# A change to a kernel

A Trainium2 kernel in raw Bass. Each change is traced through the code before it is run; then its result is given, and at the end why.

## The inputs

From the reference program:

~~~python
D_MODEL = 1024
BATCH = 1
SEQ = 1024
DEPTH = 2
DEC_BATCH = 8
DEC_SEQ = 8
PAST_LEN = 8192
PAGE_SIZE = 128
N_EVEN = (DEPTH + 1) // 2
N_ODD = DEPTH // 2
HG_HEADS = 4
HG_KDIM = 128
HG_VDIM = D_MODEL // 2 // HG_HEADS
HG_QDIM = HG_HEADS * HG_KDIM
HG_WIDTH = HG_HEADS * HG_VDIM
MLA_HEADS = 4
QK_NOPE = 128
QK_ROPE = 64
V_HEAD = 128
Q_LORA = 384
KV_LORA = 256
LAT_DIM = KV_LORA + QK_ROPE
MLA_WIDTH = MLA_HEADS * V_HEAD
MLA_SCALE = (QK_NOPE + QK_ROPE) ** -0.5
ROPE_THETA = 10000.0
Q_BLOCK = 128
NEG_BIG = -1e30
TINY = 1e-30
GLA_HEADS = 4
GLA_KEY = D_MODEL // 2
GLA_VAL = D_MODEL
GLA_HK = GLA_KEY // GLA_HEADS
GLA_HV = GLA_VAL // GLA_HEADS
GATE_RANK = 16
GATE_TAU = 16.0
D_FF = 4 * D_MODEL
CHUNK = 64
EPS = 1e-6
EVEN_SPLIT = [HG_QDIM, HG_QDIM, HG_WIDTH, HG_WIDTH, Q_LORA, KV_LORA, QK_ROPE]
EVEN_COLS = sum(EVEN_SPLIT)
ODD_SPLIT = [GLA_KEY, GLA_KEY, GLA_VAL, GLA_VAL, GATE_RANK]
ODD_COLS = sum(ODD_SPLIT)
kernel_name = 'hybrid_hgrn2_mla_gla_decode_step'
~~~

The reference program's inputs, by name, type and shape:

~~~text
x_prompt: float32 [1, 1024, 1024]
x_sample: float32 [8, 8, 1024]
cache_mla: float32 [1, 640, 128, 320]
state_hgrn: float32 [1, 8, 4, 128, 128]
state_gla: float32 [1, 8, 4, 128, 256]
page_table: int32 [8, 64]
norm_mix: float32 [2, 1024]
norm_mlp: float32 [2, 1024]
norm_final: float32 [1024]
w_in_even: float32 [1, 1024, 2752]
lower_bounds: float32 [1, 512]
hgrn_norm: float32 [1, 128]
q_norm: float32 [1, 384]
w_uq: float32 [1, 384, 768]
kv_norm: float32 [1, 256]
w_uk: float32 [1, 4, 256, 128]
w_uv: float32 [1, 4, 256, 128]
w_out_even: float32 [1, 1024, 1024]
w_in_odd: float32 [1, 1024, 3088]
w_alpha2: float32 [1, 16, 512]
b_alpha: float32 [1, 512]
gla_norm: float32 [1, 256]
w_out_odd: float32 [1, 1024, 1024]
w_up: float32 [2, 1024, 4096]
w_down: float32 [2, 4096, 1024]
~~~

## The kernel

This version passes the check below. Parts that the changes do not touch are left out, as marked.

~~~python
import math
from contextlib import ExitStack
import numpy as np
import concourse.bass as bass
from concourse import mybir
F32 = mybir.dt.float32
F32R = mybir.dt.float32r
I32 = mybir.dt.int32
ACT = mybir.ActivationFunctionType
ALU = mybir.AluOpType
AX = mybir.AxisListType
P = 128
D = 1024
KD = D // P
SEQ = 1024
NB, TS = 8, 8
NS = NB * TS
T = SEQ + NS
HEADS = 4
# ... lines 20 to 24 left out
Q_LORA, KV_LORA, ROPE = 384, 256, 64
LAT = KV_LORA + ROPE
# ... lines 27 to 33 left out
LEVELS = [1, 2, 4, 8, 16, 32, 64]
Z_Q, Z_F, Z_I, Z_G, Z_CQ, Z_CKV, Z_KR = 0, 512, 1024, 1536, 2048, 2432, 2688
# ... lines 36 to 49 left out
    def sb(self, name, shape, dt=F32):
        return self.stack.enter_context(self.nc.sbuf_tensor(f"{self.name}_{name}", shape, dt))
# ... lines 52 to 57 left out
    def sem(self, name):
        self.sems.append(self.nc.alloc_semaphore(f"{self.name}_{name}"))
        return self.sems[-1]
# ... lines 61 to 68 left out
def mm3(pe, out, w_hi, w_lo, x_hi, x_lo, first, last, onto=False):
# ... lines 70 to 81 left out
        K.const_in, K.first_in, K.second_in = (s.carried(n) for n in ("const_in", "first_in", "second_in"))
        K.x_in = [s.carried(f"x_in{k}") for k in range(KD)]
# ... lines 84 to 104 left out
def store_stage(nc, K):
    with Stage(nc, "store") as s:
# ... lines 107 to 110 left out
        weight_in = s.sem("weight_in")
# ... lines 112 to 116 left out
        def rows(tile):
# ... lines 118 to 162 left out
    def __init__(self, s, K, sq, own=None):
        self.K, self.sq, self.own = K, sq, own
# ... lines 165 to 195 left out
        self.K, self.sq = K, sq
# ... lines 197 to 216 left out
        self.views, self.hi_done, self.lo_done = (raw, w_hi, w_lo), hi_done, lo_done
# ... lines 218 to 227 left out
def load_following(sp, K, following, done):
    sp.dma_start(K.first[:].rearrange("p (k n) -> p k n", n=P), following).then_inc(done, 16)
# ... lines 230 to 269 left out
def mlp_stage(nc, K, name, norm, w_up, w_down, following):
    PAIRS, HALF = FF // (2 * P), T // 2
    C = HALF // 2
    N = len(PRODUCTS)
# ... lines 274 to 293 left out
    with Stage(nc, name) as s:
# ... lines 295 to 317 left out
        following_in = s.sem("following_in")
# ... lines 319 to 818 left out
        def _(pe):
# ... lines 820 to 847 left out
            def means():
                pe.wait_ge(last_added, 1)
                for c in (2, 0, 1):
                    t0, tn = Norm.SUMS[c]
                    pe.matmul(mean_bank(c), K.ones[:], K.acc[:, t0:t0 + tn], start=True, stop=True).then_inc(mean_in, 1)
# ... lines 853 to 893 left out
            for v, p in DOWN:
# ... lines 895 to 909 left out
                        pe.wait_ge(alo_pool, len(ON_POOL) * (b - 1) + ON_POOL.index(n) + 1)
                product(i, bank, 2, a_form(b, n)[0:2], p in STARTS)
            pe.wait_ge(added, step_down[UNITS - 2, 4] - STEPS_UP + 1)
            keep_running(pe, K, X[UNITS % 2][:, 0, :], 4)
def even_stage(nc, K, M, following):
    GROUPS = [("q", i) for i in range(HEADS)] + [("cq", i) for i in range(3)] + [("ckv", i) for i in range(2)] + [("kr", 0)]
    GROUPS += [(kind, i) for kind in "fig" for i in range(HEADS)]
    N = len(GROUPS)
    BASE = dict(q=Z_Q, f=Z_F, i=Z_I, g=Z_G, cq=Z_CQ, ckv=Z_CKV, kr=Z_KR)
# ... lines 919 to 925 left out
    with Stage(nc, "even") as s:
# ... lines 927 to 931 left out
        own = SquaresAhead(s, K, sq)
        norm = Norm(s, K, None, own)
# ... lines 934 to 936 left out
        sums = [K.xT[:, 6, :], K.xT[:, 7, :]]
        high, low = split_x(K, 0, x_hi, x_lo)
        raw_in = [s.sem("raw_in0"), s.sem("raw_in1")]
        hi_done, lo_done = s.sem("hi_done"), s.sem("lo_done")
        summed, evacuated = s.sem("summed"), s.sem("evacuated")
        xhi_done, xlo_done = s.sem("xhi_done"), s.sem("xlo_done")
        z_out = M.z_out = [s.carried("z_out0"), s.carried("z_out1")]
        M.z_stored = [16 * len(STORED[i::2]) for i in range(2)]
        following_in, const_in, weight_in = (s.sem(n) for n in ("following_in", "const_in", "weight_in"))
        lat_squared, lat_added, lat_mean, lat_logged, lat_rstd, lat_normed = (s.sem(n) for n in (
            "lat_squared", "lat_added", "lat_mean", "lat_logged", "lat_rstd", "lat_normed"))
        first = FirstWeights(s, K.first, *(v[:, 0].rearrange("p k n -> p (k n)") for v in (w_hi, w_lo)), hi_done, lo_done)
        s.take_over([K.const_in, K.first_in, K.second_in, *K.x_in])
        second = K.acc[:, 0:KD * P].rearrange("p (k n) -> p k n", n=P)
# ... lines 951 to 956 left out
        def _(sp):
# ... lines 958 to 970 left out
            for g in range(2, N + 2):
# ... lines 972 to 974 left out
                if g == 4:
                    for dst, src in ((M.cos, K.c_cos), (M.sin, K.c_sin), (M.rot, K.c_rot), (M.diag, K.c_causal)):
                        sp.dma_start(dst[:], src).then_inc(const_in, 16)
                    sp.dma_start(M.w_uq[:], K.w_uq[0].rearrange("(k p) (h n) -> p k h n", p=P, h=HEADS)).then_inc(const_in, 16)
                    sp.dma_start(M.wuk[:], K.w_uk[0].rearrange("h (k p) n -> p (h k) n", p=P)).then_inc(const_in, 16)
                    for k in range(2):
                        sp.dma_start(M.wuv[:, k, :, :], K.w_uv[0][:, k * P:(k + 1) * P, :].rearrange("h p v -> p h v")
                                     ).then_inc(const_in, 16)
                if g == N:
                    sp.wait_ge(lo_done, (N + 1) // 2 * 2 - 1)
                    load_following(sp, K, following, following_in)
                store(g - 2)
            sp.wait_ge(const_in, 16 * 8)
            sp.wait_ge(following_in, 16)
        @block.scalar
        def _(act):
            def split(g):
                i = g % 2
# ... lines 993 to 999 left out
            def squares(n, name):
                slot, count, _, _ = LATENTS[name]
                for k in range(count):
# ... lines 1003 to 1008 left out
                    act.activation(out, K.xT[:, slot + k, :], ACT.Square).then_inc(lat_squared, 1)
# ... lines 1010 to 1017 left out
            act.wait_ge(K.const_in, 32)
# ... lines 1019 to 1029 left out
            for k in range(KD):
                own.square(act, k)
# ... lines 1032 to 1045 left out
        def _(dve):
# ... lines 1047 to 1055 left out
            for k in range(1, KD):
                own.add(dve, k)
# ... lines 1058 to 1076 left out
            def normalise(n, name):
                slot, count, _, weight = LATENTS[name]
                dve.wait_ge(lat_rstd, n + 1)
                dve.wait_ge(weight_in, 48)
# ... lines 1081 to 1095 left out
        def _(pool):
            with nc.allow_non_contiguous_dma(reason="a column of each norm weight, once"):
                pool.dma_start(norm_q[:], K.q_norm[0].rearrange("(k p) -> p k", p=P)).then_inc(weight_in, 16)
                pool.dma_start(norm_kv[:], K.kv_norm[0].rearrange("(k p) -> p k", p=P)).then_inc(weight_in, 16)
                pool.dma_start(M.lb[:, 0, :], K.lower_bounds[0].rearrange("(h p) -> p h", p=P)).then_inc(weight_in, 16)
# ... lines 1101 to 1108 left out
        def _(pe):
            pe.sem_inc(evacuated, 6)
            pe.wait_ge(K.const_in, 32)
# ... lines 1112 to 1140 left out
def latent_stage(nc, K, M):
# ... lines 1142 to 1161 left out
    with Stage(nc, "latent") as s:
# ... lines 1163 to 1174 left out
        hq, logf, hk, sig = (K.xT[:, i, :] for i in (M.HQ, M.LOGF, M.HK, M.SIG))
# ... lines 1176 to 1201 left out
        def _(pe):
# ... lines 1203 to 1245 left out
            for n in range(9):
                b, rows = bank(("rows", n)), (P if n < 8 else NS)
# ... lines 1248 to 1278 left out
        def _(act):
# ... lines 1280 to 1288 left out
            for name, reader in USES:
                if reader == "A":
                    copies(act, copy, name, read_act)
                if name == ("v", 3):
                    act.wait_ge(row_in, 32)
                    act.activation(hk, logf, ACT.Sigmoid, scale=-1.0).then_inc(sig_made, 1)
                    act.wait_ge(sig_made, 1)
                    act.activation(logf, logf, ACT.Sigmoid).then_inc(sig_made, 1)
# ... lines 1297 to 1309 left out
        def _(dve):
# ... lines 1311 to 1333 left out
            def mix_gate():
                dve.wait_ge(sig_made, 2)
                dve.wait_ge(lb_made, 6)
                dve.tensor_scalar(logf, logf, M.lb[:, 4, 0:1], M.lb[:, 3, 0:1], ALU.mult, ALU.add).then_inc(f_mixed, 1)
                dve.wait_ge(f_mixed, 1)
                dve.tensor_scalar(logf, logf, TINY, None, ALU.max).then_inc(f_clamped, 1)
# ... lines 1340 to 1379 left out
def prompt_attention_stage(nc, K, M):
    TILES = [(h, qt) for h in range(HEADS) for qt in (range(8) if h % 2 == 0 else range(7, -1, -1))]
    N = len(TILES)
# ... lines 1383 to 1388 left out
    with Stage(nc, "pattn") as s:
# ... lines 1390 to 1394 left out
        S = [s.ps(f"S{i}", [P, SEQ]) for i in range(2)]
        PT = s.ps("PT", [P, 8, P])
        O = [s.ps(f"O{i}", [P, 512]) for i in range(2)]
        q_swapped = s.sem("q_swapped")
        scored, masked, topped, ntopped = s.sem("scored"), s.sem("masked"), s.sem("topped"), s.sem("ntopped")
# ... lines 1400 to 1408 stand in the diff
        page_in = [s.sem(f"page_in{i}") for i in range(M.AHEAD)]
        block = s.block()
        @block.sync
# ... lines 1412 to 1427 stand in the diff
            pool.wait_ge(table_in, 32)
# ... lines 1429 to 1435 left out
            hq = K.xT[:, M.HQ, :]
            pool.tensor_tensor(hq, hq, K.xT[:, M.SIG, :], ALU.mult).then_inc(q_silu, 1)
# ... lines 1438 to 1442 left out
        def _(dve):
# ... lines 1444 to 1466 left out
            def running_sum():
                logf = K.xT[:, M.LOGF, :]
# ... lines 1469 to 1475 stand in the diff
                if n + 1 < N:
# ... lines 1477 to 1515 left out
        def _(pe):
            def score(n):
# ... lines 1518 to 1526 left out
                own = h % 2
                for c, (k0, kn) in enumerate(chunks):
                    side = own if not wide(n) else c
                    of = slice(ROPE * side, ROPE * side + ROPE)
                    if side == own:
# ... lines 1532 to 1561 left out
                if n:
                    value(n - 1)
            value(N - 1)
            pe.wait_ge(expd, N)
            keep_running(pe, K, S[0], 5)
def even_mix_stage(nc, K, M):
    Q = HEADS * TS
    GR, BL = 4, 4
    STEPS = NB * PAGES // (GR * BL)
    PER = STEPS // NB
    GROUPS = STEPS * GR
# ... lines 1573 to 1582 left out
    C = SEQ // P
    L, LS, UC = len(LEVELS) + 1, 4, 4
    SLOTS = 2 * STEPS // HEADS
    LEAD = 4
# ... lines 1587 to 1589 left out
    def banks_in_order():
        uses = [(("k", 0, u), "D" if u in DVE_UNITS else "A") for u in range(units(0))]
        def of_slot(slot):
            for h in range(HEADS):
                own = slot + LEAD - SLOTS * h
                if own == VALUES_AT:
                    uses.extend((("v", h, g), "A") for g in range(3))
                if own == 9:
                    uses.extend((("d", h, g), "A") for g in range(3))
                if own == 11:
                    uses.append((("U", h, 0), "D"))
                if own == 13:
                    uses.append((("U", h, 1), "D"))
                if own == 17:
# ... lines 1604 to 1624 left out
    with Stage(nc, "mix") as s:
# ... lines 1626 to 1629 left out
        fold, acc, m, den, pn, m_new, den_new = M.fold, M.acc, M.m, M.den, M.pn, M.m_new, M.den_new
# ... lines 1631 to 1635 left out
        hq, logf, hk, hb, soft, q_dec = (K.xT[:, i, :] for i in (M.HQ, M.LOGF, M.HK, M.HB, 4, 5))
        x = [K.xT[:, 6, :], K.xT[:, 7, :]]
# ... lines 1638 to 1640 left out
        vg = s.sb("vg", [P, T])
        k_tok, v_tok = s.sb("k_tok", [P, C + 1, P]), s.sb("v_tok", [P, C + 1, P])
        a = s.sb("a", [P, C + 1, P])
# ... lines 1644 to 1650 stand in the diff
        KB = [s.ps(f"KB{i}", [P, 512]) for i in range(KT)]
        S, O, HB = s.ps("S", [P, 512]), s.ps("O", [P, 512]), s.ps("HB", [P, C, P])
# ... lines 1653 to 1662 left out
        sn_made, sn_masked, sn_topped, nm_made, pn_made = (s.sem(n) for n in (
            "sn_made", "sn_masked", "sn_topped", "nm_made", "pn_made"))
        h_const, h_norm, f_in, q_in, v_in, gate_in, s0_in = (s.sem(n) for n in (
            "h_const", "h_norm", "f_in", "q_in", "v_in", "gate_in", "s0_in"))
        ho_stored, s0_stored, state_stored, row_back = (s.sem(n) for n in ("ho_stored", "s0_stored", "state_stored", "row_back"))
        cleared = s.sem("cleared")
        k_sig, q_sig, f_sig, gate_sigged, f_mixed, f_clamped, k_ready = (s.sem(n) for n in (
            "k_sig", "q_sig", "f_sig", "gate_sigged", "f_mixed", "f_clamped", "k_ready"))
        q_silu, q_ready, logged, clamped, b_made, k_diff, expb_out, k_decay = (s.sem(n) for n in (
            "q_silu", "q_ready", "logged", "clamped", "b_made", "k_diff", "expb_out", "k_decay"))
        q_dec_made, k_dec_made, diffed, decayed, x_made, paired, a_out = (s.sem(n) for n in (
            "q_dec_made", "k_dec_made", "diffed", "decayed", "x_made", "paired", "a_out"))
        s_made, h_valued, h_o_out, rstd_out, own_made, us_out = (s.sem(n) for n in (
            "s_made", "h_valued", "h_o_out", "rstd_out", "own_made", "us_out"))
        gate_made, normed, final, last_made = (s.sem(n) for n in ("gate_made", "normed", "final", "last_made"))
        s.take_over(M.o_stored)
        block = s.block()
        def row(base, h):
            return slice(base + h * P, base + (h + 1) * P)
# ... lines 1682 to 1709 left out
        def _(sp):
# ... lines 1711 to 1713 left out
            def store_s0(h):
                sp.wait_ge(us_out, 2 * h + 2)
                sp.dma_start(K.hgrn_sample[:, h, :, :].rearrange("b k v -> k b v"), s0[:]).then_inc(s0_stored, 16)
            def store_o(h):
# ... lines 1718 to 1724 stand in the diff
                if h:
# ... lines 1726 to 1733 stand in the diff
            def next_query(h):
                sp.wait_ge(x_made, 7 * h + 7)
                sp.wait_ge(paired, L * h + 1)
                sp.wait_ge(q_dec_made, h + 1)
                sp.dma_start(hq, K.z[row(Z_Q, h + 1), :]).then_inc(q_in, 16)
            def store_state(h):
                sp.wait_ge(s_made, C * h + C)
                sp.dma_start(K.hgrn_prompt[h, :, :], state[:, C - 1, :]).then_inc(state_stored, 16)
# ... lines 1742 to 1768 stand in the diff
            for step in range(STEPS):
                slot(2 * step)
                if step + 2 < STEPS:
                    fetch_keys(step + 2)
                slot(2 * step + 1)
            sp.wait_ge(x_made, 7 * HEADS)
            sp.wait_ge(paired, L * HEADS)
            sp.wait_ge(*filled(("d", HEADS - 1, 2)))
            sp.wait_ge(diffed, 7 * HEADS)
            sp.wait_ge(ho_stored, 16 * (HEADS - 1))
            for h in range(HEADS - 1):
                sp.dma_start(K.xT[:, h, :], K.mix[row(0, h), :]).then_inc(row_back, 16)
            for h, free in enumerate((None, None, (h_valued, 2 * HEADS), (gate_made, HEADS))):
                if free is not None:
                    sp.wait_ge(*free)
                sp.dma_start(K.xT[:, 3 + h, 0:SEQ], K.mix[row(4 * P, h), 0:SEQ]).then_inc(row_back, 16)
            store_s0(HEADS - 1)
            sp.wait_ge(state_stored, 16 * HEADS)
            sp.wait_ge(s0_stored, 16 * HEADS)
            sp.wait_ge(row_back, 16 * (2 * HEADS - 1))
        @block.gpsimd
        def _(pool):
            with nc.allow_non_contiguous_dma(reason="norm weights, once"):
                pool.dma_start(w_norm[:], K.hgrn_norm[0].rearrange("(c p) -> p c", p=P)).then_inc(h_norm, 16)
# ... lines 1793 to 1801 left out
            def difference(h, n):
# ... lines 1803 to 1810 left out
                w, d = width(n), LEVELS[n]
# ... lines 1812 to 1815 left out
            def own_values(h):
# ... lines 1817 to 1819 left out
                pool.tensor_tensor(v_own[:], v_tok[0:NS, C:C + 1, :].broadcast_to([NS, NB, P]),
                                   own[:].unsqueeze(2).broadcast_to([NS, NB, P]), ALU.mult).then_inc(own_made, 1)
            def gate_silu(h):
                pool.wait_ge(gate_sigged, h + 1)
                pool.tensor_tensor(vg[:], vg[:], gate_sig, ALU.mult).then_inc(gate_made, 1)
# ... lines 1825 to 1835 left out
            fetch(1)
# ... lines 1837 to 1843 stand in the diff
            for step in range(STEPS):
# ... lines 1845 to 1850 left out
        def _(pe):
# ... lines 1852 to 1895 left out
            def value(step):
# ... lines 1897 to 1901 left out
                for h in range(HEADS):
                    if 2 * (step + 1) == SLOTS * h + 16 - LEAD:
                        pe.wait_ge(h_o_out, h + 1)
                    if h and 2 * (step + 1) == SLOTS * h + 4 - LEAD:
                        pe.wait_ge(a_out, L * h + 1)
                for r in range(BL):
                    for j in range(GR):
                        row = r * (KV_LORA if j in turned_groups(M, step) else LAT)
                        end = pe.matmul(O[j * Q:(j + 1) * Q, 0:KV_LORA], pT[:, place[r], j * Q:(j + 1) * Q],
                                        latents(step, j)[:, row:row + KV_LORA], start=(r == 0), stop=(r == BL - 1))
# ... lines 1912 to 1920 left out
            def level(h, li):
# ... lines 1922 to 1927 left out
                else:
                    pe.wait_ge(x_made, 7 * h + li)
                    pe.wait_ge(a_out, L * h + li)
# ... lines 1931 to 1948 left out
            def head_values(h):
                pe.wait_ge(a_out, L * h + L)
# ... lines 1951 to 1957 left out
                pe.wait_ge(s0_in, 16 * h + 16)
# ... lines 1959 to 1977 left out
            def slot(n):
                for h in range(HEADS):
# ... lines 1980 to 1984 left out
                    if own_slot == VALUES_AT:
                        pe.wait_ge(v_in, 16 * h + 16)
# ... lines 1987 to 2186 left out
        def _(dve):
# ... lines 2188 to 2204 left out
            def gather(step):
# ... lines 2206 to 2208 left out
                if step % PER == 0:
                    dve.tensor_copy(acc[:, b, :], O[:, 0:KV_LORA]).then_inc(gathered, 1)
# ... lines 2211 to 2217 left out
            def mix_gate(h):
                dve.wait_ge(f_sig, h)
                dve.tensor_scalar(logf, logf, lb[:, 4, h:h + 1], lb[:, 3, h:h + 1], ALU.mult, ALU.add).then_inc(f_mixed, 1)
                dve.wait_ge(f_mixed, h)
                dve.tensor_scalar(logf, logf, TINY, None, ALU.max).then_inc(f_clamped, 1)
                dve.wait_ge(k_sig, h)
                dve.tensor_scalar(hk, hk, lb[:, 4, h:h + 1], None, ALU.mult).then_inc(k_ready, 1)
            def running_sum(h):
                dve.wait_ge(logged, h)
                dve.tensor_scalar(logf, logf, 0.0, None, ALU.min).then_inc(clamped, 1)
# ... lines 2228 to 2230 left out
                dve.tensor_tensor_scan(hb, starts[:], logf, 0.0, ALU.mult, ALU.add).then_inc(b_made, 1)
# ... lines 2232 to 2253 left out
            def scale(h, n):
# ... lines 2255 to 2260 left out
                if n >= 2:
                    dve.wait_ge(paired, L * h + n)
# ... lines 2263 to 2266 left out
            def keep(h, li):
                dve.wait_ge(paired, L * h + li + 1)
                if li == 0:
# ... lines 2270 to 2274 left out
                    dve.copy_predicated(a[0:NS, C, 0:NS], levels[0:NS, 0, 0:NS], pair[0]).then_inc(a_out, 1)
# ... lines 2276 to 2278 left out
                dve.wait_ge(a_out, L * h + li)
# ... lines 2280 to 2286 left out
                end.then_inc(a_out, 1)
# ... lines 2288 to 2302 left out
            def sample_states(h):
                dve.wait_ge(h_valued, 2 * h + 2)
                for j in range(2):
                    dve.wait_ge(*filled(("S", h, j)))
                    b = bank_of(("S", h, j))
                    for n in range(4):
                        bi = 4 * j + n
                        end = dve.scalar_tensor_tensor(out=s0[:, bi, :], in0=s0[:, bi, :],
# ... lines 2311 to 2318 left out
            def apply_gate(h):
                dve.wait_ge(gate_made, h + 1)
                dve.wait_ge(normed, h + 1)
                dve.tensor_tensor(ho, ho, vg[:], ALU.mult).then_inc(final, 1)
# ... lines 2323 to 2370 left out
            dve.wait_ge(sn_topped, 1)
            dve.tensor_scalar(nm_new[:], m_new[:], -SCALE, None, ALU.mult).then_inc(nm_made, 1)
            dve.wait_ge(cleared, 1)
            dve.wait_ge(h_norm, 16)
            dve.wait_ge(h_const, 48)
            for n in range(-2 - LEAD, -LEAD):
                slot(n)
            for n in range(-LEAD, 0):
                slot(n)
# ... lines 2380 to 2392 left out
def odd_stage(nc, K, G, following):
# ... lines 2394 to 2397 left out
    N = len(GROUPS)
# ... lines 2399 to 2402 left out
    GATE_COLS, QUARTERS = 32, 4
    ZB, DB = 6, 4
    FORMS = len(LEVELS) + 2
    K_DEC, Q_DEC = len(LEVELS), len(LEVELS) + 1
    LS = 4
# ... lines 2408 to 2426 left out
    with Stage(nc, "odd") as s:
# ... lines 2428 to 2436 left out
        rstd, a1 = norm.rstd, K.acc
# ... lines 2438 to 2441 left out
        hi_done, lo_done = s.sem("hi_done"), s.sem("lo_done")
# ... lines 2443 to 2453 left out
        following_in, cleared = s.sem("following_in"), s.sem("cleared")
        first = FirstWeights(s, K.first, *(v[:, 0].rearrange("p k n -> p (k n)") for v in (w_hi, w_lo)), hi_done, lo_done)
# ... lines 2456 to 2469 left out
        def _(sp):
# ... lines 2471 to 2484 left out
            def load_scan():
# ... lines 2486 to 2494 left out
                sp.dma_start(G.levels, K.c_levels).then_inc(scan_in, 16)
            load(1)
            sp.dma_start(K.x_save, K.xT[:]).then_inc(scan_in, 16)
            sp.dma_start(G.own[:], K.c_own).then_inc(scan_in, 16)
            sp.wait_ge(cleared, 2)
# ... lines 2500 to 2503 left out
            sp.dma_start(starts[:], K.c_starts).then_inc(starts_in, 16)
# ... lines 2505 to 2520 left out
            sp.wait_ge(following_in, 16)
        @block.scalar
        def _(act):
# ... lines 2524 to 2537 left out
            def decay(h, n):
# ... lines 2539 to 2548 left out
                act.activation(half(d, LEVELS[n], True), half(d, LEVELS[n], True), ACT.Exp).then_inc(decayed, 1)
# ... lines 2550 to 2578 left out
        def _(dve):
# ... lines 2580 to 2620 left out
            def scale(h, n):
# ... lines 2622 to 2628 left out
                if n == Q_DEC:
                    C = SEQ // P
# ... lines 2631 to 2682 left out
        def _(pe):
# ... lines 2684 to 2695 left out
            def gate():
                rows = KD // QUARTERS
# ... lines 2698 to 2727 left out
def gla_stage(nc, K, G):
    VC = 2
    V = VC * P
    C = SEQ // P
    L, LS = len(LEVELS) + 1, 4
# ... lines 2733 to 2735 left out
    UC = 512 // V
    SLOTS = L
# ... lines 2738 to 2776 left out
    with Stage(nc, "gla") as s:
# ... lines 2778 to 2784 left out
        state, s0 = s.sb("state", [P, C, V]), s.sb("s0", [P, 2, NB, V])
        v_own = s.sb("v_own", [NS, 4, V])
        levels, own, last_dec = G.levels, G.own, G.last_dec
        own4, w_norm = s.sb("own4", [NS, 4]), G.w_norm
        HB, PB = s.ps("HB", [P, C, P]), s.ps("PB", [P, 512])
# ... lines 2790 to 2792 left out
        norm_in, cleared, own4_made = s.sem("norm_in"), s.sem("cleared"), s.sem("own4_made")
        k_in, v_in, q_in, gate_in, s0_in = (s.sem(n) for n in ("k_in", "v_in", "q_in", "gate_in", "s0_in"))
        filled, read_act, read_dve = s.sem("filled"), s.sem("read_act"), s.sem("read_dve")
        paired, a_out, s_made, o_read, o_summed, own_made, us_made = (s.sem(n) for n in (
            "paired", "a_out", "s_made", "o_read", "o_summed", "own_made", "us_made"))
        rstd_out, gate_made, normed, final = (s.sem(n) for n in ("rstd_out", "gate_made", "normed", "final"))
# ... lines 2799 to 2823 left out
        def rows(base, h, width=P):
# ... lines 2825 to 2884 left out
        def _(pool):
# ... lines 2886 to 2909 left out
            def store_s0(h):
                pool.wait_ge(us_made, 4 * h + 4)
                pool.dma_start(K.gla_sample[:, h, :, :].rearrange("b k v -> k b v"), s0[:, h % 2, :, :]).then_inc(s0_stored[h % 2], 16)
# ... lines 2913 to 3209 left out
def even_out_stage(nc, K, M, following):
    N, GR = KD, 4
# ... lines 3212 to 3216 left out
    with Stage(nc, "evenout") as s:
# ... lines 3218 to 3229 left out
        hi_done, lo_done = s.sem("hi_done"), s.sem("lo_done")
        summed, evacuated = s.sem("summed"), s.sem("evacuated")
        xhi_done, xlo_done, x_back, following_in = (s.sem(n) for n in ("xhi_done", "xlo_done", "x_back", "following_in"))
# ... lines 3233 to 3236 left out
        first = FirstWeights(s, K.first, *(v[:, 0].rearrange("p k n -> p (k n)") for v in (w_hi, w_lo)), hi_done, lo_done)
        block = s.block()
        wv = K.w_out_even[0].rearrange("(k p) n -> p k n", p=P)
        ends = slice(M.PER - 1, M.PER * NB, M.PER)
# ... lines 3241 to 3439 left out
def odd_out_stage(nc, K, G, following):
    N, VC, LAST = KD, 2, 6
    V = VC * P
    with Stage(nc, "oddout") as s:
# ... lines 3444 to 3450 left out
        hi_done, lo_done = s.sem("hi_done"), s.sem("lo_done")
        summed, evacuated = s.sem("summed"), s.sem("evacuated")
        xhi_done, xlo_done, x_back, following_in = (s.sem(n) for n in ("xhi_done", "xlo_done", "x_back", "following_in"))
        o_summed, mean_made, logged, rstd_out, normed, final = (s.sem(n) for n in (
            "o_summed", "mean_made", "logged", "rstd_out", "normed", "final"))
        first = FirstWeights(s, K.first, *(v[:, 0].rearrange("p k n -> p (k n)") for v in (w_hi, w_lo)), hi_done, lo_done)
# ... lines 3457 to 3460 left out
        def _(sp):
            def load(g):
                sp.dma_start(raw[g % 2], wv[:, :, g * P:(g + 1) * P]).then_inc(raw_in[g % 2], 16)
            def back(k):
                sp.wait_ge(xlo_done, k + 1)
                sp.dma_start(K.xT[:, k, :], K.x_save[:, k, :]).then_inc(x_back, 16)
# ... lines 3467 to 3479 left out
            sp.wait_ge(following_in, 16)
# ... lines 3481 to 3487 left out
        def _(act):
            def high(k):
                if k >= LAST:
                    act.wait_ge(final, k - LAST + 1)
                act.activation(x_hi[:, k, :], K.xT[:, k, :], ACT.Copy).then_inc(xhi_done, 1)
# ... lines 3493 to 3520 left out
        def _(dve):
            def low(k):
                dve.wait_ge(xhi_done, k + 1)
                dve.tensor_tensor(x_lo[:, k, :], K.xT[:, k, :], r32(x_hi[:, k, :]), ALU.subtract).then_inc(xlo_done, 1)
# ... lines 3525 to 3527 left out
            def gate(c):
                dve.wait_ge(normed, c + 1)
                dve.tensor_tensor(K.xT[:, LAST + c, :], o[:, c, :], G.last_gate[:, c, :], ALU.mult).then_inc(final, 1)
# ... lines 3531 to 3547 left out
            for g in range(N):
                for c, (t0, tn) in enumerate(CHUNKS):
                    dve.wait_ge(summed, 3 * g + c + 1)
                    dve.tensor_tensor(K.xT[:, g, t0:t0 + tn], K.xT[:, g, t0:t0 + tn], bank[g % 2][c][:, 0:tn], ALU.add
# ... lines 3552 to 3595 left out
def first_mixers(nc, K, between, following):
    with ExitStack() as stack:
        M = Kit()
        def keep(on, name, shape, dt=F32):
            return on.enter_context(nc.sbuf_tensor(f"mla_{name}", shape, dt))
        M.wuv, M.rows_new = keep(stack, "wuv", [P, 2, HEADS, P]), keep(stack, "rows_new", [NS, LAT])
        M.ckv_new, M.kpe_new = keep(stack, "ckv_new", [P, 2, NS]), keep(stack, "kpe_new", [P, NS])
        M.qs = keep(stack, "qs", [P, 3, NB, HEADS, TS])
        M.AHEAD, M.COME, M.TWICE = 4, 3, tuple(step for step in range(NB * PAGES // 16) if step % 2 == 0 and step)
        M.HQ, M.LOGF, M.HK, M.HB, M.SIG = 0, 1, 2, 3, 6
        M.lb = keep(stack, "lb", [P, 5, HEADS])
        M.lat, M.index = keep(stack, "lat", [P, M.AHEAD, 4 * LAT]), keep(stack, "index", [P, NB * PAGES // 4], I32)
        with ExitStack() as prompt:
            M.diag = keep(prompt, "diag", [P, P])
            M.w_uq, M.wuk = keep(prompt, "w_uq", [P, 3, HEADS, 192]), keep(prompt, "wuk", [P, 2 * HEADS, P])
            M.cos, M.sin, M.rot = (keep(prompt, n, [P, w]) for n, w in (("cos", T), ("sin", T), ("rot", P)))
            even_stage(nc, K, M, between)
            M.ckv, M.kpe = K.xT[:, 3:5, :], K.xT[:, 5, :]
            M.rows, M.qn, M.qpe = (keep(prompt, n, w) for n, w in (
                ("rows", [P, 8, LAT]), ("qn", [P, HEADS, T]), ("qpe", [P, 2, T])))
            M.kn, M.v = keep(prompt, "kn", [P, HEADS, SEQ]), keep(prompt, "v", [P, 8, HEADS * P])
            latent_stage(nc, K, M)
            prompt_attention_stage(nc, K, M)
        Q, M.PER = HEADS * TS, PAGES // 16
        M.fold, M.acc = keep(stack, "fold", [P, Q]), keep(stack, "acc", [P, NB, KV_LORA])
        M.m, M.den = keep(stack, "m", [P, NB * M.PER]), keep(stack, "den", [P, NB * M.PER])
        M.pn, M.m_new, M.den_new = keep(stack, "pn", [Q, NB, NS]), keep(stack, "m_new", [Q, NB]), keep(stack, "den_new", [Q, NB])
        even_mix_stage(nc, K, M)
        even_out_stage(nc, K, M, following)
def second_mixer(nc, K, between, following):
    with ExitStack() as stack:
        G = Kit()
        def keep(name, shape, dt=F32):
# ... lines 3629 to 3631 left out
        G.last_dec, G.own = keep("last_dec", [P, HEADS, SEQ // P + NB]), keep("own", [NS, NB])
        L = len(LEVELS) + 1
        G.levels = G.starts[:, 0:L * P].bitcast(I32).rearrange("p (l t) -> p l t", l=L)
        G.w_norm, G.rstd = keep("w_norm", [P, 2]), keep("rstd", [P, T])
        G.last_gate, G.last_sq, G.last_o = (G.f[:, i:i + 2, :] for i in (0, 2, 4))
        odd_stage(nc, K, G, between)
        gla_stage(nc, K, G)
        odd_out_stage(nc, K, G, following)
def program(nc, K):
    with ExitStack() as stack:
        def keep(name, shape, dt=F32):
            return stack.enter_context(nc.sbuf_tensor(name, shape, dt))
        K.xT = keep("xT", [P, KD, T])
        K.ident, K.ones = keep("ident", [P, P]), keep("ones", [P, P])
        K.norms, K.eps = keep("norms", [P, 4, KD]), keep("eps", [P, 1])
        K.first, K.acc = keep("first", [P, KD * P]), keep("acc", [P, T])
# ... lines 3648 to 3657 left out
def constants():
# ... lines 3659 to 3669 left out
    tok, row = np.arange(NS), np.arange(HEADS * TS)
    seen = ((tok[None, None, :] // TS == np.arange(NB)[None, :, None])
            & (tok[None, None, :] % TS <= (row % TS)[:, None, None]))
    pairs = [s == t] + [(s // (2 * m) == t // (2 * m)) & (s % (2 * m) < m) & (t % (2 * m) >= m) for m in LEVELS]
# ... lines 3674 to 3676 left out
    return dict(c_ident=np.eye(P, dtype=f), c_cos=cos, c_sin=sin, c_rot=rot, c_causal=causal,
                c_newmask=np.where(seen, 0, NEG).astype(f), c_levels=np.stack(pairs, 1).astype(np.int32),
                c_starts=starts, c_own=(tok[:, None] // TS == np.arange(NB)[None, :]).astype(f),
                c_unit=(i % 32).astype(f)[:, None])
def turned_tokens(x_prompt, x_sample):
    rows = np.concatenate([x_prompt[0], x_sample.reshape(NS, D)])
    return rows.reshape(T, KD, P).transpose(2, 1, 0)
# ... lines 3684 to 3696 left out
    K = Kit()
    K.x_prompt, K.x_sample = a["x_prompt"][0], a["x_sample"].rearrange("b t d -> (b t) d")
    K.cache, K.page_table = a["cache_mla"][0], a["page_table"].rearrange("(a b) p -> a (b p)", a=1)
    K.cache_turned, K.cache_values = a["cache_turned"], a["cache_values"]
    K.state_hgrn, K.state_gla = a["state_hgrn"], a["state_gla"]
    K.norm_mix, K.norm_mlp, K.norm_final = a["norm_mix"], a["norm_mlp"], a["norm_final"]
    K.w_in_even, K.w_out_even, K.w_in_odd, K.w_out_odd = a["w_in_even"], a["w_out_even"], a["w_in_odd"], a["w_out_odd"]
    K.w_up, K.w_down, K.w_uq, K.w_uk, K.w_uv = a["w_up"], a["w_down"], a["w_uq"], a["w_uk"], a["w_uv"]
    K.q_norm, K.kv_norm, K.hgrn_norm, K.gla_norm = a["q_norm"], a["kv_norm"], a["hgrn_norm"], a["gla_norm"]
    K.lower_bounds, K.w_alpha2, K.b_alpha = a["lower_bounds"], a["w_alpha2"], a["b_alpha"]
    K.c_ident, K.c_cos, K.c_sin, K.c_rot, K.c_causal = a["c_ident"], a["c_cos"], a["c_sin"], a["c_rot"], a["c_causal"]
    K.c_newmask, K.c_levels, K.c_starts, K.c_own = a["c_newmask"], a["c_levels"], a["c_starts"], a["c_own"]
    K.c_unit = a["c_unit"]
    K.x_turned, K.c_norms = a["x_turned"], a["c_norms"]
    K.z = nc.dram_tensor("projections", [Z_ROWS, T], F32, kind="Internal").ap()
    K.mix = nc.dram_tensor("mixed", [D, T], F32, kind="Internal").ap()
    K.forms = nc.dram_tensor("forms", [HEADS, len(LEVELS) + 2, P, T], F32, kind="Internal").ap()
    K.hidden = nc.dram_tensor("hidden", [len(PRODUCTS), FF // (2 * P), P, T // 2], F32, kind="Internal").ap()
    K.x_save = nc.dram_tensor("residual", [P, KD, T], F32, kind="Internal").ap()
    K.y_prompt, K.y_sample = o["y_prompt"][0], o["y_sample"].rearrange("b t d -> (b t) d")
    K.rows_prompt = o["mla_rows_prompt"][0, 0]
    K.rows_sample = o["mla_rows_sample"][0].rearrange("b t c -> (b t) c")
    K.hgrn_prompt, K.hgrn_sample = o["hgrn_state_prompt"][0, 0], o["hgrn_state_sample"][0]
    K.gla_prompt, K.gla_sample = o["gla_state_prompt"][0, 0], o["gla_state_sample"][0]
# ... lines 3721 to 3735 left out
~~~

## The check

Each version is built for the chip and then run in the instruction-level simulator with its race detector on. The run must end, and the outputs must be finite and agree with the reference within bounds. A version can fail by a data race, a semaphore race, a deadlock, NaN or inf, wrong values, a read of memory that it has not written, or a refusal by the build. The simulator fills memory that was never written with NaN and refuses most reads of bytes that still belong to an earlier tile. The race detector takes semaphore waits and drains, with what follows from them, as order. Queue order serves between TensorE's matmuls and transposes, except in the row-tile case below; on another engine it does not order a compute instruction's write after an earlier compute instruction's read, whatever the distance. It also counts as data races, when nothing orders them, two engines on one PSUM bank and 32-partition quadrant, reads included; two matmuls from different row tiles of one tiling mode into one bank and quadrant; and two Pool instructions in which different Q7 cores both read or both write the same 16 partitions, the cores being counted from each operand's start partition. A wait on an engine's compute instruction covers its earlier compute instructions. Most reads of SBUF or PSUM bytes last written under another tensor's name are refused, padding included.

## Change 1, to the kernel above

~~~diff
--- before.py
+++ after.py
@@ -1400,9 +1400,10 @@
         expd, inverted, p_ready, turned = s.sem("expd"), s.sem("inverted"), s.sem("p_ready"), s.sem("turned")
         out_lo, out_hi, valued, o_out = s.sem("out_lo"), s.sem("out_hi"), s.sem("valued"), s.sem("o_out")
         M.kd = nc.alloc_sbuf_tensor_at("mla_kd", [P, 2, 4, LAT], F32, offset=219104)
+        M.levels = nc.alloc_sbuf_tensor_at("mla_levels", [P, len(LEVELS) + 1, P], I32, offset=219104 - 4 * P * (len(LEVELS) + 1))
         M.kd_in = [s.carried("kd_in0"), s.carried("kd_in1")]
         stored = M.o_stored = [s.carried("stored0"), s.carried("stored1")]
-        rows_out = s.sem("rows_out")
+        ends = s.sem("ends")
         pages, unit = s.sb("pages", [P, NB * PAGES], I32), s.sb("unit", [P, 1])
         table_in, index_made, starts_in, q_silu, clamped = (s.sem(n) for n in (
             "table_in", "index_made", "starts_in", "q_silu", "clamped"))
@@ -1412,16 +1413,17 @@
         def _(sp):
             sp.dma_start(pages[:], K.page_table.broadcast_to([P, NB * PAGES])).then_inc(table_in, 16)
             sp.dma_start(unit[:], K.c_unit).then_inc(table_in, 16)
-            sp.dma_start(K.xT[:, 7, :], K.c_starts).then_inc(starts_in, 16)
-            sp.dma_start(K.rows_prompt.rearrange("(i p) c -> p i c", p=P), M.rows[:]).then_inc(rows_out, 16)
-            sp.dma_start(K.rows_sample, M.rows_new[:]).then_inc(rows_out, 16)
+            sp.dma_start(K.acc[:], K.c_starts).then_inc(starts_in, 16)
+            sp.dma_start(K.rows_prompt.rearrange("(i p) c -> p i c", p=P), M.rows[:]).then_inc(ends, 16)
+            sp.dma_start(K.rows_sample, M.rows_new[:]).then_inc(ends, 16)
             sp.wait_ge(table_in, 32)
             for step in range(2):
                 ask_for_keys(sp, K, M, pages, step)
+            sp.dma_start(M.levels[:], K.c_levels).then_inc(ends, 16)
             for h in range(HEADS):
                 sp.wait_ge(o_out, 8 * h + 8)
                 sp.dma_start(K.mix[512 + h * P:512 + (h + 1) * P, 0:SEQ], o[:, h % 2, :]).then_inc(stored[h % 2], 16)
-            sp.wait_ge(rows_out, 32)
+            sp.wait_ge(ends, 48)
         @block.gpsimd
         def _(pool):
             parts = M.index.shape[1] * P // pages.shape[1] // 8
@@ -1469,7 +1471,7 @@
                 dve.wait_ge(starts_in, 16)
                 dve.tensor_scalar(logf, logf, 0.0, None, ALU.min).then_inc(clamped, 1)
                 dve.wait_ge(clamped, 1)
-                dve.tensor_tensor_scan(K.xT[:, M.HB, :], K.xT[:, 7, :], logf, 0.0, ALU.mult, ALU.add)
+                dve.tensor_tensor_scan(K.xT[:, M.HB, :], K.acc[:], logf, 0.0, ALU.mult, ALU.add)
             soften(0)
             for n in range(N):
                 divide(n)
@@ -1644,7 +1646,7 @@
         state, s0 = s.sb("state", [P, C, P]), s.sb("s0", [P, NB, P])
         v_own = s.sb("v_own", [NS, NB, P])
         pages = nc.alloc_sbuf_tensor_at("mix_pages", [P, NB * P], I32, offset=nc.sbuf_base - 4 * NB * P)[NS:NS + 1, 0:NB * PAGES]
-        levels, starts, own = s.sb("levels", [P, L, P], I32), K.acc, s.sb("own", [NS, NB])
+        levels, starts, own = M.levels, K.acc, s.sb("own", [NS, NB])
         M.kd_more, M.kd_more_in = s.sb("kd_more", [P, 4, LAT]), s.sem("kd_more_in")
         last_dec = s.sb("last_dec", [P, C + NB])
         w_norm, lb = s.sb("w_norm", [P, 1]), M.lb
@@ -1718,7 +1720,6 @@
                 sp.wait_ge(final, h + 1)
                 sp.dma_start(K.mix[row(0, h), :], ho).then_inc(ho_stored, 16)
             def next_state(h):
-                store_s0(h - 1)
                 sp.wait_ge(s0_stored, 16 * h)
                 sp.dma_start(s0[:], K.state_hgrn[0][:, h, :, :].rearrange("b k v -> k b v")).then_inc(s0_in, 16)
             def next_gate(h):
@@ -1726,8 +1727,9 @@
                     sp.wait_ge(b_made, h)
                 sp.dma_start(logf, K.z[row(Z_F, h + 1), :]).then_inc(f_in, 16)
             def next_value(h):
+                sp.wait_ge(final, h)
+                sp.dma_start(vg[:], K.z[row(Z_I, h), :]).then_inc(v_in, 16)
                 store_o(h - 1)
-                sp.dma_start(vg[:], K.z[row(Z_I, h), :]).then_inc(v_in, 16)
             def output_gate(h):
                 sp.wait_ge(*filled(("v", h, 2)))
                 sp.dma_start(vg[:], K.z[row(Z_G, h), :]).then_inc(gate_in, 16)
@@ -1742,27 +1744,26 @@
             def slot(n):
                 for h in range(HEADS):
                     own_slot = n + LEAD - SLOTS * h
-                    if own_slot == 1 and h:
-                        next_state(h)
-                    if own_slot == 2 and h + 1 < HEADS:
-                        next_gate(h)
                     if own_slot == 2 and h:
                         next_value(h)
-                    if own_slot == 5:
+                    if own_slot == 4 and h:
+                        store_s0(h - 1)
+                    if own_slot == 6:
+                        next_state(h)
+                    if own_slot == 8:
                         output_gate(h)
+                    if own_slot == 10 and h + 1 < HEADS:
+                        next_gate(h)
                     if own_slot == 12 and h + 1 < HEADS:
                         next_query(h)
                     if own_slot == 14:
                         store_state(h)
             sp.dma_start(newmask, K.c_newmask).then_inc(mask_in, 16)
-            sp.dma_start(starts[:], K.c_starts).then_inc(h_const, 16)
-            sp.dma_start(levels[:], K.c_levels).then_inc(h_const, 16)
             sp.dma_start(own[:], K.c_own).then_inc(h_const, 16)
             sp.dma_start(vg[:], K.z[row(Z_I, 0), :]).then_inc(v_in, 16)
             for i in range(2):
                 sp.wait_ge(M.o_stored[i], 16 * HEADS // 2)
             sp.dma_start(pages, K.page_table).then_inc(table_in, 16)
-            sp.dma_start(s0[:], K.state_hgrn[0][:, 0, :, :].rearrange("b k v -> k b v")).then_inc(s0_in, 16)
             sp.wait_ge(table_in, 16)
             for n in range(-LEAD, 0):
                 slot(n)
@@ -1837,7 +1838,7 @@
             for i in range(2):
                 pool.wait_ge(M.o_stored[i], 16 * HEADS // 2)
             pool.memset(a[:], 0.0).then_inc(cleared, 1)
-            pool.wait_ge(h_const, 48)
+            pool.wait_ge(h_const, 16)
             fetch(2)
             for n in range(-2 - LEAD, 0):
                 slot(n)
~~~

### Trace

1. Hunks in order.
   - Pattn allocations: `M.levels`, [P, 8, P] I32, fixed at 219104 - 4096 = 215008, under `M.kd`. `rows_out` becomes `ends`.
   - Pattn SP: `c_starts` goes to `K.acc` instead of `K.xT[:, 7, :]`. A levels load is added on `ends`, and the last wait rises from 32 to 48.
   - Pattn DVE: the scan reads `K.acc[:]`.
   - Mix allocations: `levels` is `M.levels`, no longer a stage tensor.
   - Mix SP helpers: `next_state` loses `store_s0`. `next_value` waits on `final`, loads `vg`, then stores `o`.
   - Mix SP `slot`: value at 2, store_s0 at 4, state at 6, output gate at 8, next gate at 10. Two constant loads on `h_const` and the initial `s0` load go.
   - Mix Pool: the `h_const` wait falls from 48 to 16.

2. Placement of `M.levels`. Its bytes are 215008 to 219104. `M.kd` is 2·4·320·4 = 10240 bytes, 219104 to 229344, inside 224 KiB = 229376. The two touch but do not overlap. Does the stack reach 215008 in pattn? The persistent tensors are about 44.4 KB (xT 34816, acc 4352, first 4096 and small ones). The mixers' outer tensors are about 30.3 KB, of which `lat` is 20480. The prompt tensors are about 92.2 KB. That is about 167 KB before the stage's own tensors, leaving roughly 32 KB once the 16 KiB of DMA scratch is taken off. The list of stage tensors is left out, so the total cannot be formed. In mix, the stage gives up exactly the 4096 bytes that the fixed place takes, so the sum there is unchanged.

3. The `ends` count in pattn. Increments are rows_prompt 16, rows_sample 16 and levels 16, in all 48. The wait is `sp.wait_ge(ends, 48)`. The full count means that all three have landed, so levels is in SBUF before SP leaves the stage. Its name in mix is the same object, `M.levels`, so a read there meets bytes written under that name. The dtype I32 matches `c_levels`, and the shape [P, 8, P] matches the stacked `pairs`.

4. `K.acc` as `starts`. It is [P, T], 1088 columns, the same width as the xT plane that it replaces. The DMA increments `starts_in`, and `running_sum` does `dve.wait_ge(starts_in, 16)` before the scan. Both SBUF operands start at partition 0, so the quadrant hazard of two-input Vector instructions does not arise. In mix `starts` is still `K.acc`, and `M.acc` is a different tensor ("mla_acc"). Does anything in pattn or early mix write `K.acc` otherwise? No printed line does, though parts of both stages are left out. The data needed by mix's scan is therefore already in place.

5. `vg` in `next_value(h)`, for h = 1: `sp.wait_ge(final, 1)` precedes the load. `final` is incremented by `dve.tensor_tensor(ho, ho, vg[:], ALU.mult)`, the gate's last read of `vg`, so the overwrite is ordered after it. `store_o(0)` afterwards waits for `final` 1, already met. For h = 3 the wait is `final` 3, again head 2's product. Swapping load and store opens no conflict, since the store reads `ho`.

6. `s0`. STEPS is 8·64/16 = 32 and SLOTS is 64/4 = 16. For h = 0, own_slot 6 is n = 2, in step 1 of the main loop. `next_state(0)` waits for `s0_stored` 0 and loads, giving `s0_in` 16. PE asks `s0_in` 16h + 16 in `head_values`, which also waits `a_out` L·h + L. For h = 1, own_slot 4 is n = 16: `store_s0(0)` waits `us_out` 2 and sends 16. At own_slot 6, n = 18, `next_state(1)` waits 16. The store precedes the reload through its semaphore, so the write after read is ordered. At the end `store_s0(3)` brings `s0_stored` to 64 = 16·HEADS. The four loads give 64 on `s0_in`, as before.

7. `next_gate(h)` moves from 2 to 10. It loads logf for head h + 1 behind `sp.wait_ge(b_made, h)`, which stands under `if h:`. A later load is no less safe against readers of logf. It could hold up a consumer, but the slot of `mix_gate` is left out.

8. Now `h_const`. The remaining printed increment is `sp.dma_start(own[:], K.c_own).then_inc(h_const, 16)`. The removed ones were starts and levels, 16 each, so the old total was 48 and the new one is 16. Who waits? Pool: `pool.wait_ge(h_const, 16)`, changed to suit. DVE: before its first slots stand
   `dve.wait_ge(cleared, 1)`, `dve.wait_ge(h_norm, 16)`, `dve.wait_ge(h_const, 48)`.
   No hunk reaches that line; the last one ends at Pool's slot loop. Could another increment make up 32? The old total of three loads matched 48 exactly on both engines, `w_norm` goes to `h_norm`, and no added line increments `h_const`. The new levels load counts on `ends`, and the new starts load on `starts_in`, neither of them `h_const`.

9. What follows. The value stays at 16 and DVE stops before `for n in range(-2 - LEAD, -LEAD): slot(n)`. No DVE slot work of mix runs, so there is no `f_clamped` beyond what pattn made, no `x_made` from DVE, no `a_out` and no `final`. SP in `slot` then meets `next_query(0)` at own_slot 12, whose wait `q_dec_made` and the pairing cannot complete. PE in `level` has waits on `x_made` and `a_out` for the second level of head 0 that cannot be met. Even if the others got further, `sp.wait_ge(final, 1)` in `next_value(1)` would never pass. The stall does not depend on timing.

10. The pairing with Pool: lowering its wait to 16 is consistent, since own is the only load left on the semaphore. Levels and starts are covered by the preceding stage's waits. The omission is on DVE alone.

11. Weighing. The fixed placement could in principle overlap the stack, but mix's sum is unchanged and pattn seems to have room. The unseen readers of logf and `K.acc` leave a race merely possible. The DVE wait for 48 against a total of 16 is certain on every schedule. The forecast is a hang in the mix stage, with the Vector queue standing at `h_const`.

Verdict before the run: it deadlocks (chance of passing: 3 in 100).

### Result

The version deadlocked.

~~~text
DeadlockException: Deadlock detected!
simulate(): machine quiescent with 12 timeline(s) still parked — deadlock:
  Core 0: DVE is stuck at I-11985 (TensorTensor, kernel.py:2239): mix_h_const (Sem109) is 16 and must be >= 48. Everything found on this core that adds to it has run; SP I-4355 (DMACopy, kernel.py:1762) is the last in program order.
  Core 0: SP is stuck at I-4478 (TensorLoad, kernel.py:1375): mix_scored (Sem135) is 1 and must be >= 2. PE I-7655 (Matmult, kernel.py:1885) would add 1, but comes 46 instructions after I-7602, where PE is stuck; 30 more instructions would add to it.
  Core 0: ACT is stuck at I-11063 (Activation, kernel.py:2040): mix_topped (Sem137) is 0 and must be >= 1. DVE I-11990 (TensorScalarPtr, kernel.py:2202) would add 1, but comes 3 instructions after I-11985, where DVE is stuck; 31 more instructions would add to it.
~~~

## Trying a fix

Steps 8 and 9 of the trace found this fault. The message's DVE wait is `dve.wait_ge(h_const, 48)`, with `mix_h_const` at 16 from `own` alone. SP at `mix_scored` and ACT at `mix_topped` wait behind DVE. The repair lowers this count to 16, as on Pool.

~~~diff
--- before.py
+++ after.py
@@ -2374,5 +2374,5 @@
             dve.wait_ge(cleared, 1)
             dve.wait_ge(h_norm, 16)
-            dve.wait_ge(h_const, 48)
+            dve.wait_ge(h_const, 16)
             for n in range(-2 - LEAD, -LEAD):
                 slot(n)
~~~

One load of 16 remains on `h_const`, so a wait for 16 is met and still covers `own`; `levels` and `starts` landed under the waits of the stage before. The risk is a second fault behind the first: the moved loads of `s0`, `vg` and logf meet left-out waits, `K.acc` could have an unseen earlier reader, and the slots of PE and DVE must fit the new order. None of these shows in the printed lines. Chance of passing: 77 in 100.

The patched version passed the check.

The run confirms that 16 at DVE's wait suffices, on the simulator alone (the patched version was not run on a chip). The patch cures the fault: DVE still waits for `own`, and nothing of the change is given up. The text before the run puts SP "behind DVE", but the message puts it behind PE at I-7602, and PE's own wait is not printed, so that link is only likely. No hunk was tested alone.

## Why change 1 failed

The rule comes from code arithmetic and the message: a wait above a semaphore's whole supply never passes. Before the change, the loads of `starts`, `levels` and `own` supplied exactly the count that DVE and Pool asked for. The Trainium skill's page "Debugging Trainium Hangs" names unsatisfiable semaphore waits as a hang cause, so a chip would hang too (not run).

The trace in hindsight. The trace's forecast was right, and step 8 decided it.

Step 9 is false in at least two places. "SP in `slot` then meets `next_query(0)` at own_slot 12": that slot is n = 8, in step 4, and the message shows SP already parked at a TensorLoad that waits for `mix_scored`. "no `f_clamped` beyond what pattn made": the printed earlier `f_clamped` increment is in `latent_stage`, while pattn's `running_sum` increments `clamped`.

Step 2 rested on left-out stage tensors; the builds and runs show that the fixed placement was accepted. The failing run stopped before mix's DVE slots and could not settle the doubts on mix's scan of `K.acc` and on the moved logf load. The patched version keeps both and passed, so the check found no race in either.

To carry over. When loads are removed from or moved off a shared semaphore, add up the increments that remain and compare every engine's wait on it, including waits in lines that the diff does not touch.
